# A change to a kernel

A Trainium2 kernel in Tile for eight cores. Each change is traced through the code before it is run; then its result is given, and at the end why.

## The inputs

From the reference program:

~~~python
D_MODEL = 2048
BATCH = 1
SEQ = 256
DEPTH = 1
ATTN_WIDTH = D_MODEL // 2
HEAD_DIM = 64
N_DIFF_HEADS = ATTN_WIDTH // (2 * HEAD_DIM)
SSM_WIDTH = D_MODEL // 2
SSM_GROUP = 16
N_SSM_GROUPS = SSM_WIDTH // SSM_GROUP
SSM_STATE = 64
D_FF = -(-8 * D_MODEL // (3 * 256)) * 256
IN_COLS = 3 * ATTN_WIDTH + SSM_WIDTH + 2 * D_MODEL
Q_BLOCK = 128
EPS = 1e-6
DT_MIN = 1e-3
DT_MAX = 1e-1
NEG_INF = -1e30
kernel_name = "hybrid_diffattn_s5_gated_block"
_first_inputs = setup_float32
_narrow_inputs = setup_float32
~~~

The reference program's inputs, by name, type and shape, before any split over the cores:

~~~text
x: bfloat16 [1, 256, 2048]
w_in: bfloat16 [1, 2048, 8192]
lambda_q1: bfloat16 [1, 64]
lambda_k1: bfloat16 [1, 64]
lambda_q2: bfloat16 [1, 64]
lambda_k2: bfloat16 [1, 64]
subln_w: bfloat16 [1, 128]
ssm_a_re: bfloat16 [1, 64, 64]
ssm_a_im: bfloat16 [1, 64, 64]
ssm_log_dt: bfloat16 [1, 64]
ssm_b_re: bfloat16 [1, 64, 64, 16]
ssm_b_im: bfloat16 [1, 64, 64, 16]
ssm_c_re: bfloat16 [1, 64, 16, 64]
ssm_c_im: bfloat16 [1, 64, 16, 64]
ssm_d: bfloat16 [1, 64, 16]
w_glu: bfloat16 [1, 1024, 1024]
b_glu: bfloat16 [1, 1024]
w_attn_branch: bfloat16 [1, 1024, 2048]
w_ssm_branch: bfloat16 [1, 1024, 2048]
w_out: bfloat16 [1, 2048, 2048]
norm_mix_pre: bfloat16 [1, 2048]
norm_mix_post: bfloat16 [1, 2048]
w_ffn_gate: bfloat16 [1, 2048, 5632]
w_ffn_up: bfloat16 [1, 2048, 5632]
w_ffn_down: bfloat16 [1, 5632, 2048]
norm_ffn_pre: bfloat16 [1, 2048]
norm_ffn_post: bfloat16 [1, 2048]
~~~

## The kernel

This version passes the check below. Parts that the changes do not touch are left out, as marked.

~~~python
import math
from concourse import mybir
import concourse.bass as bass
BF = mybir.dt.bfloat16
F32 = mybir.dt.float32
QDT = mybir.dt.float32
ALU = mybir.AluOpType
ACT = mybir.ActivationFunctionType
AX = mybir.AxisListType
CORES = ("core_a", "core_b", "hbm")
D = 2048
EPS = 1e-6
LAM_INIT = 0.8 - 0.6 * math.exp(-0.3 * 0)
TWO_PI = 6.2831845
MAGIC = 12582912.0
GROUPS = [list(range(8))]
def input_shard_spec():
    last = (None, None, CORES)
    return {
        "w_glu": last,
        "w_attn_branch": last,
        "w_ssm_branch": last,
# ... lines 23 to 37 left out
def kernel(tc, ins, outs):
    nc = tc.nc
    V, S, G, T = nc.vector, nc.scalar, nc.gpsimd, nc.tensor
    sync_dep = mybir.DependencyInfo(mybir.DependencyClass.Sync, mybir.DependencyReason.DATA)
    E_ = mybir.EngineType
    with tc.sbuf_pool(name="sb", bufs=1) as sb, tc.psum_pool(name="ps", bufs=1) as ps, \
# ... lines 44 to 46 left out
        def sbt(shape, dt, name, **kw):
            return cur[0].tile(shape, dt, name=name, **kw)
        def mm():
            return ps.tile([128, 512], F32, name="mm", bufs=6)
        def trp(shape, dt):
            return ps.tile(shape, dt, name="tr", bufs=2)
# ... lines 53 to 74 left out
        def pt(shape, dt, name, **kw):
            return prep.tile(shape, dt, name=name, **kw)
# ... lines 77 to 81 left out
        def xload(n):
            sm.dma_start(out=x_tok[:, :, 512 * n:512 * n + 512], in_=xv[:, :, 512 * n:512 * n + 512])
# ... lines 84 to 86 left out
        G.dma_start(out=vec_s[8:12, :].rearrange("i (g p) -> i g p", g=2),
                    in_=lib_t[0].rearrange("(i g o) -> i g o", g=2, o=1).to_broadcast([4, 2, 64]))
        sm.dma_start(out=vec_s[4:8, :], in_=ins["ssm_a_im"][0].rearrange("(i g) p -> i (g p)", i=4))
        xload(1)
# ... lines 91 to 103 left out
        def wload(out, in_, win=6):
            d = nc.sync.dma_start(out=out, in_=in_)
            if len(wq) >= win:
                tc.add_manual_dep(d.ins, wq[-win].ins.name, sync_dep, reason="window")
            wq.append(d)
            return d
        def gload(out, in_, after, win=3):
            d = wload(out, in_, win)
            tc.add_manual_dep(d.ins, after.ins.name, sync_dep, reason="gate")
            return d
        w_in = sbt([128, 16 * 1024], BF, "w_in", tag="big")
        win = ins["w_in"][0].rearrange("(k p) c -> p k c", p=128)
        def wpart(k0, n):
            return w_in[:, 16 * k0:16 * (k0 + n)].rearrange("p (k c) -> p k c", c=n)
        w_s, w_q, w_k, w_v = (wpart(128 * i, 128) for i in range(4))
        w_ga, w_gs = wpart(512, 256), wpart(768, 256)
        def inload(t, base, n, after=None, **kw):
            for k in range(0, 16, 8):
                src = win[:, k:k + 8, bass.ds(pid * n + base, n)]
                if after is not None:
                    gload(t[:, k:k + 8, :], src, after, **kw)
                else:
                    wload(t[:, k:k + 8, :], src, **kw)
        inload(w_s, 3072, 128)
        ident = sbt([128, 128], BF, "ident")
        ident_f = sbt([128, 128], F32, "ident_f")
        G.memset(ident_f[:], 0.0)
        G.affine_select(out=ident_f[:], in_=ident_f[:], compare_op=ALU.not_equal, fill=1.0, base=0, pattern=[[-1, 128]], channel_multiplier=1)
        with tc.collective(replica_groups=GROUPS, shared_outs=[t[:] for t in shared], sems=20) as cc:
# ... lines 133 to 135 left out
            kk = sbt([128, 41], F32, "kk")
            G.iota(kk[:, 0:9], pattern=[[1, 9]], base=0, channel_multiplier=0, allow_small_or_imprecise_dtypes=True)
            G.iota(kk[:, 9:41], pattern=[[8, 32]], base=0, channel_multiplier=0, allow_small_or_imprecise_dtypes=True)
            for ri, nm in enumerate(("ssm_b_re", "ssm_b_im")):
                G.dma_start(out=b_sb[:, ri], in_=ins[nm][0].rearrange("(i g) p h -> (g p) i h", g=2))
# ... lines 141 to 153 left out
            V.memset(Pexp[:], 0.0)
            V.tensor_copy(ident[:], ident_f[:])
            dmask = sbt([128, 32], F32, "dmask")
            V.tensor_reduce(out=dmask[:], in_=ident_f[:].rearrange("p (i j) -> p j i", i=4), axis=AX.X, op=ALU.add)
# ... lines 158 to 162 left out
            def rsq(o, i):
                G.tensor_tensor(o, i, mhalf[:, 0:o.shape[1]], ALU.pow)
            def cols(vec, n, name):
                p = trp([128, 64], BF)
                T.transpose(p[:, 0:n], vec[:], ident[0:n, 0:n])
                o = sbt([128, n], F32, name)
                V.tensor_copy(o[:], p[:, 0:n])
                return o
            sem = list(cc.sems)
            def gather(dst, src, s, pat="R p f -> S p R f"):
                cc.remote_dma_broadcast_einops(dst, src, remote_sem=s, repeat=pat)
                cc.wait_inc(s, 16, acquire=[dst])
            sq = sbt([128, 2], F32, "sq")
            jx = pt([128, 256], BF, "jx")
            def xtr(n):
                p = ps.tile([128, 4, 256], BF, name="mm", bufs=6)
                for j in range(4):
                    for a in range(2):
                        T.transpose(p[:, j, 128 * a:128 * a + 128], x_tok[:, a, 512 * n + 128 * j:512 * n + 128 * j + 128], ident[:])
                return p
            def xev(p, *ks):
                for k in ks:
                    V.tensor_scalar(xuT[:, k], p[:, k % 4], npre[:, k:k + 1], None, ALU.mult)
            def xev_a(p, *ks):
                for k in ks:
                    S.activation(xuT[:, k], p[:, k % 4], ACT.Copy, scale=npre[:, k:k + 1])
# ... lines 189 to 205 left out
            G.tensor_tensor(mag[:, 2, :], mag[:, 1, :], mag[:, 1, :], ALU.mult)
            G.tensor_tensor(mag[:, 3:5, :], mag[:, 1:3, :], mag[:, 2, :].unsqueeze(1).to_broadcast([128, 2, 4]), ALU.mult)
            G.tensor_tensor(mag[:, 5:9, :], mag[:, 1:5, :], mag[:, 4, :].unsqueeze(1).to_broadcast([128, 4, 4]), ALU.mult)
            G.memset(Kexp[:], 0.0)
            G.memset(Qexp[:, 0], 0.0)
            dec = pt([128, 2, 4, 32], F32, "dec")
            G.tensor_copy(dec[:].rearrange("p r i c -> p i r c"), mag[:, 8, :].unsqueeze(2).unsqueeze(3).to_broadcast([128, 4, 2, 32]))
            G.memset(dec[:, :, :, 0:1], 0.0)
            tw = pt([128, 41, 4], F32, "tw")
            V.tensor_tensor(tw[:], kk[:].unsqueeze(2).to_broadcast([128, 41, 4]), th[:].unsqueeze(1).to_broadcast([128, 41, 4]), ALU.mult)
            npre = cols(vec_n, 17, "npre")
            dcol = npre[:, 16:17]
# ... lines 218 to 222 left out
            V.scalar_tensor_tensor(ang[:].rearrange("p r k i -> p r (k i)"), twm[:].rearrange("p r k i -> p r (k i)"), MAGIC,
                                   twf.unsqueeze(1).to_broadcast([128, 2, 164]), ALU.subtract, ALU.subtract)
            x1 = xtr(1)
            cs = pt([128, 2, 41, 4], F32, "cs")
# ... lines 227 to 230 left out
            pw = pt([128, 2, 9, 4], F32, "pw")
            V.tensor_tensor(pw[:], cs[:, :, 0:9, :], mag[:].unsqueeze(1).to_broadcast([128, 2, 9, 4]), ALU.mult)
            def cmul(eng, o, coef, k0, rr, val, vr):
                eng.tensor_tensor(o[:], coef[:, rr, k0:k0 + 8, :].unsqueeze(3).to_broadcast([128, 8, 4, 16]),
                                  val[:, vr].unsqueeze(1).to_broadcast([128, 8, 4, 16]), ALU.mult)
            def c4(nm, dt_):
                return prep.tile([128, 8, 4, 16], dt_, name=nm, bufs=2)
            x2 = xtr(2)
            c_t = pt([128, 2, 4, 16], F32, "c_t")
            cp = trp([128, 2, 64], F32)
            idg = ident[:].rearrange("p (i g h) -> p g i h", i=4, g=2)
            for g in range(2):
                for r in range(2):
                    T.matmul(cp[64 * g:64 * g + 64, r, :], c_nat[:, r, :], idg[:, g], start=True, stop=True, tile_position=(0, 64 * g))
            x3 = xtr(3)
            S.copy(c_t[:].rearrange("p r i h -> p r (i h)"), cp[:])
            for a in range(2):
                x_i = S.activation(jx[:], xo_sb[:, a], ACT.Square, scale=1.0 / math.sqrt(D), accum_out=sq[:, a:a + 1])
# ... lines 249 to 267 left out
            wload(w_sb[:, 0:4], wsv[:, 0:4], win=3)
            wps = trp([128, 512], F32)
            def warmup(n):
                for i in range(n):
                    T.matmul(wps[:], zrow[:, 0:128], zrow[:], start=True, stop=True)
            warmup(4)
            xev_a(x1, 4, 5, 6, 7)
            xev_a(x2, 8, 9, 10, 11)
# ... lines 276 to 291 left out
            fB = pt([128, 2, 8, 4], F32, "fB")
            V.tensor_tensor(fA[:], pw[:, :, 0:8, :], f_ri[:, 0].unsqueeze(1).unsqueeze(1).to_broadcast([128, 2, 8, 4]), ALU.mult)
            V.tensor_tensor(fB[:], pw[:, :, 0:8, :], f_ri[:, 1].unsqueeze(1).unsqueeze(1).to_broadcast([128, 2, 8, 4]), ALU.mult)
            V.tensor_sub(fp[:, 0], fA[:, 0], fB[:, 1])
            V.tensor_add(fp[:, 1], fA[:, 1], fB[:, 0])
# ... lines 297 to 315 left out
            def proj(w, p, k0=0, k1=16):
                for k in range(k0, k1):
                    T.matmul(p, w[:, k, :], xuT[:, k, :], start=(k == 0), stop=(k == 15))
            def rowbc(col, p):
                T.matmul(p, col.to_broadcast([128, 128]), ident_f[:], start=True, stop=True)
            Pt = pt([128, 2, 8, 128], BF, "Pt")
            def pexp_t(r):
                pp = trp([128, 8, 128], BF)
                for k in range(8):
                    T.transpose(pp[:, k, :], Pexp[:, r, k].rearrange("p i g h -> p (i g h)"), ident[:])
                return pp
            pu = mm()
            proj(w_s, pu[:, 0:256], 0, 12)
            pp0 = pexp_t(0)
            S.copy(Pt[:, 0], pp0[:])
            proj(w_s, pu[:, 0:256], 12, 16)
            for a in range(2):
                rowbc(r0[:, a:a + 1], pu[:, 256 + 128 * a:384 + 128 * a])
            pp1 = pexp_t(1)
            S.copy(Pt[:, 1], pp1[:])
            r0b = sbt([128, 256], F32, "r0b")
            V.tensor_copy(r0b[:], pu[:, 256:512])
# ... lines 338 to 343 left out
            proj(w_q, pq[:, 0:256], 0, 7)
            vfp = trp([128, 64], BF)
            T.transpose(vfp[:, 0:16], vec_f[:], ident[0:16, 0:16])
            Ev = pu[:, 256:512].rearrange("p (r i c) -> p r i c", r=2, i=4)
            umv = umask[:].rearrange("p i (c t) -> p i c t", t=8)
            for r in range(2):
                for k in range(8):
                    T.matmul(Ev[:, r], Pt[:, r, k, :], umv[:, :, :, 7 - k], start=(k == 0), stop=(k == 7), skip_group_check=True)
            c_n = pt([128, 2, 4, 16], F32, "c_n")
            S.activation(c_n[:], c_t[:], ACT.Copy, scale=-1.0)
# ... lines 354 to 367 left out
            S.activation(warm[:], zero1[:], ACT.Exp)
            kp = trp([128, 8, 32], F32)
            T.matmul(kp[:, 0, :], ident[:], dmD[:], start=True, stop=True, skip_group_check=True)
            for k in range(8):
                for i in range(4):
                    for r in range(2):
                        T.matmul(kp[32 * i:32 * i + 32, k, :], Pexp[:, r, k, i].rearrange("p g h -> p (g h)"),
                                 Qexp[:, r, 0, i].rearrange("p g h -> p (g h)"), start=(r == 0 and k > 0), stop=True, tile_position=(0, 32 * i), skip_group_check=True)
            def zev(n, p, *js):
                for j in js:
                    S.activation(zin[:, 4 * n + j], p[:, j], ACT.Copy, scale=npf[:, 4 * n + j:4 * n + j + 1])
            def xnev(n, p, eng=None):
                for j in range(4):
                    k = 4 * n + j
                    if eng is None:
                        S.activation(zin[:, k], p[:, j], ACT.Copy, scale=npf[:, k:k + 1])
                    else:
                        eng.tensor_scalar(zin[:, k], p[:, j], npf[:, k:k + 1], None, ALU.mult)
            xnev(0, x0)
            for i in range(4):
                sl = slice(32 * i, 32 * i + 32)
                S.copy(Kexp[sl, :, sl], kp[sl])
            xnev(1, x1)
            vl = sbt([128, 6], F32, "vl")
# ... lines 392 to 394 left out
            proj(w_q, pq[:, 0:256], 7, 16)
            pk = trp([128, 256], F32)
            proj(w_k, pk[:])
            v_sb = sbt([128, 2, 128], BF, "v_sb")
            def vproj(a):
                pvv = mm()
                for k in range(16):
                    T.matmul(pvv[:, 0:128], xuT[:, k, 128 * a:128 * a + 128], w_v[:, k, :], start=(k == 0), stop=(k == 15))
                return lambda: S.activation(v_sb[:, a], pvv[:, 0:128], ACT.Copy, scale=r0[:, a:a + 1])
            kT = sbt([128, 256], QDT, "kT")
            za = pt([128, 2, 4, 32], F32, "za")
# ... lines 406 to 408 left out
            def rot(t):
                return cs[:, t, 9:41, :].rearrange("p c i -> p i c")
            def both(t):
                return rot(t).unsqueeze(1).to_broadcast([128, 2, 4, 32])
            V.tensor_tensor(za[:], Ev, both(0), ALU.mult)
            V.tensor_tensor(zb[:, 0], Ev[:, 1], rot(1), ALU.mult)
# ... lines 415 to 431 left out
            for k in range(8):
                T.matmul(ypv[:, :, k:8], Kexp[:, k, :], uv[:, :, 0:8 - k], start=(k == 0), stop=True, skip_group_check=True)
            for t in range(8):
                for i in range(4):
                    for r in range(2):
                        T.matmul(ypv[32 * i:32 * i + 32, 1:32, t], Qexp[:, r, t + 1, i].rearrange("p g h -> p (g h)"),
                                 st[:, r, i, 0:31], start=False, stop=True, tile_position=(0, 32 * i), skip_group_check=True)
            ys2 = sbt([128, 256], BF, "ys2")
            gq = sbt([128, 256], F32, "gq")
            GC, GS = 0.044715, math.sqrt(2.0 / math.pi)
# ... lines 442 to 450 left out
            gload(w_sb[:, 4:8], wsv[:, 4:8], ys_i)
            inload(w_gs, 6144, 256, win=3)
            prep_cm.__exit__(None, None, None)
            late_cm = tc.sbuf_pool(name="late", bufs=1, reuse_waits="tile")
            sb = late_cm.__enter__()
            cur[0] = sb
            wf8 = sbt([8, 256], BF, "wf8")
            wfp = sbt([128, 256], BF, "wfp")
            w_ab = sbt([128, 8, 256], BF, "w_ab")
            w_o = sbt([128, 16, 256], BF, "w_o")
            yh = sbt([128, 256], F32, "yh")
            def score(a, c):
                nk = 128 * (a + 1)
                sp = mm()
                sl = slice(64 * c, 64 * c + 64)
                T.matmul(sp[:, 0:nk], qT[sl, 128 * a:128 * a + 128], kT[sl, 0:nk], start=True, stop=True)
                T.matmul(sp[:, 128 * a:nk], ident[:], cmask[:], start=False, stop=True, skip_group_check=True)
                return sp
            def rmax(a, c, sp, mx):
                nk = 128 * (a + 1)
                V.tensor_reduce(out=mx[:, c:c + 1], in_=sp[:, 0:nk], axis=AX.X, op=ALU.max, negate=True)
            mxs = [sbt([128, 2], F32, "mx%d" % a) for a in range(2)]
            def sexp(a, sps, mx):
                nk = 128 * (a + 1)
                sm_ = sb.tile([128, 2], F32, name="sm", bufs=2)
                pe = []
                for c in range(2):
                    e = sb.tile([128, 256], F32, name="pexp", bufs=4)
                    S.activation(e[:, 0:nk], sps[c][:, 0:nk], ACT.Exp, bias=mx[:, c:c + 1], accum_out=sm_[:, c:c + 1])
                    pe.append(e)
                return pe, sm_
            def combine(a, pe, sm_):
                nk = 128 * (a + 1)
                rr = sb.tile([128, 2], F32, name="rr", bufs=2)
                V.reciprocal(rr[:], sm_[:])
                V.tensor_scalar(pe[1][:, 0:nk], pe[1][:, 0:nk], rr[:, 1:2], nlb[:], ALU.mult, ALU.mult)
                am = sb.tile([128, 256], BF, name="am", bufs=2)
                V.scalar_tensor_tensor(am[:, 0:nk], pe[0][:, 0:nk], rr[:, 0:1], pe[1][:, 0:nk], ALU.mult, ALU.add)
                return am
            def amt(a, am):
                aT = sb.tile([128, 2, 128], BF, name="aT", bufs=2)
                tp = trp([128, 2, 128], BF)
                for b in range(a + 1):
                    T.transpose(tp[:, b], am[:, 128 * b:128 * b + 128], ident[:])
                V.tensor_copy(aT[:, 0:a + 1], tp[:, 0:a + 1])
                return aT
            def pv(a, aT):
                op = mm()
                ss = sb.tile([128, 1], F32, name="ss", bufs=2)
                for b in range(a + 1):
                    T.matmul(op[:, 0:128], aT[:, b], v_sb[:, b], start=(b == 0), stop=(b == a))
                jk = sb.tile([128, 256], F32, name="jk", bufs=1)
                S.activation(jk[:, 0:128], op[:, 0:128], ACT.Square, accum_out=ss[:])
                return op, ss
            def yrms(ss):
                V.tensor_scalar(ss[:], ss[:], 1.0 / 128, EPS, ALU.mult, ALU.add)
                rsq(ss[:], ss[:])
            def ynorm(op, ss):
                yn = sb.tile([128, 128], BF, name="yn", bufs=2)
                V.tensor_scalar(yn[:], op[:, 0:128], ss, None, ALU.mult)
                return yn
            yag = sbt([128, 2, 2, 128], BF, "yag")
            def yfin(a, yn):
                tp = trp([128, 128], BF)
                T.transpose(tp[:], yn[:], ident[:])
                return V.tensor_scalar(yag[:, a, 1], tp[:], sub2[:], None, ALU.mult)
            ones_b = sb.tile([128, 1], BF, name="ones_b")
            V.memset(ones_b[:], 1.0)
            sga = sbt([128, 2, 256], F32, "sga")
            sgs = sbt([128, 2, 256], F32, "sgs")
            def gate_mm(w, j, a):
                p = mm()
                ts = slice(128 * a, 128 * a + 128)
                for k in range(16):
                    T.matmul(p[:, 0:128], w[:, k, 128 * j:128 * j + 128], xuT[:, k, ts], start=(k == 0), stop=(k == 15))
                return p
            def gate_ev(s_t, j, a, p):
                ts = slice(128 * a, 128 * a + 128)
                V.tensor_mul(s_t[:, j, ts], p[:, 0:128], r0b[:, ts])
                S.activation(s_t[:, j, ts], s_t[:, j, ts], ACT.Tanh, scale=0.5)
            wav = ins["w_attn_branch"][0].rearrange("(k p) c -> p k c", p=128)
            wload(w_ab[:, 0:4], wav[:, 0:4], win=3)
            v0 = vproj(0)
            s0 = [score(0, c) for c in range(2)]
            for c in range(2):
                rmax(0, c, s0[c], mxs[0])
            e0 = sexp(0, s0, mxs[0])
            v0()
            gA = gate_mm(w_ga, 0, 0)
            lp_b = trp([128, 1], F32)
            T.matmul(lp_b[:], ones_f[0:1, :], nlam[:], start=True, stop=True)
            nlb = sbt([128, 1], F32, "nlb")
            V.tensor_copy(nlb[:], lp_b[:])
            vlp = trp([128, 64], BF)
            T.transpose(vlp[:, 0:6], vec_l[:], ident[0:6, 0:6])
            V.tensor_copy(vl[:], vlp[:, 0:6])
            am0 = combine(0, *e0)
            G.tensor_scalar(yh[:], ys2[:], 0.125, None, ALU.mult)
            G.tensor_tensor(wpn[:], wpo, vl[:, 4:6], ALU.mult)
            hbg = sb.tile([128, 1], F32, name="hbg")
            sub2 = sb.tile([128, 1], F32, name="sub2")
            gB = gate_mm(w_ga, 1, 0)
            aT0 = amt(0, am0)
            s1 = [score(1, 0)]
            o0, ss0 = pv(0, aT0)
            s1.append(score(1, 1))
            V.tensor_scalar(hbg[:], bglu, 0.5, None, ALU.mult)
            V.tensor_scalar(sub2[:], subw, 0.5 * (1.0 - LAM_INIT), None, ALU.mult)
            yrms(ss0)
            rmax(1, 0, s1[0], mxs[1])
            gt = sbt([128, 256], F32, "gt")
            def glu(a):
                p = mm()
                ts = slice(128 * a, 128 * a + 128)
                for k in range(8):
                    T.matmul(p[:, 0:128], w_glu[:, k, :], ev_ys[:, k, ts], start=(k == 0), stop=(k == 7))
                S.activation(gt[:, ts], p[:, 0:128], ACT.Tanh, bias=hbg[:], scale=0.25)
            def yglu(a):
                ts = slice(128 * a, 128 * a + 128)
                return V.scalar_tensor_tensor(yag[:, a, 0], gt[:, ts], 1.0, yh[:, ts], ALU.add, ALU.mult)
            glu(0)
            yn0 = ynorm(o0, ss0[:])
            rmax(1, 1, s1[1], mxs[1])
            e1 = sexp(1, s1, mxs[1])
            yfin(0, yn0)
            y_i = yglu(0)
            gather(ev_y[0], yag[:, 0].rearrange("p c t -> p (c t)"), sem[2])
            gload(w_ab[:, 4:8], wav[:, 4:8], y_i)
            glu(1)
            am1 = combine(1, *e1)
            gate_ev(sga, 0, 0, gA)
            gate_ev(sga, 1, 0, gB)
            gate_ev(sgs, 0, 0, gate_mm(w_gs, 0, 0))
            gate_ev(sgs, 1, 0, gate_mm(w_gs, 1, 0))
            wov = ins["w_out"][0].rearrange("(k p) c -> p k c", p=128)
            wload(w_o[:, 0:8], wov[:, 0:8], win=3)
            wload(w_o[:, 8:16], wov[:, 8:16], win=3)
            sm.dma_start(out=wf8[:], in_=ins["norm_ffn_post"][0].rearrange("(b f) -> b f", b=8))
            w_gu = sbt([128, 16, 1472], BF, "w_gu")
            wgv = ins["w_ffn_gate"][0].rearrange("(k p) c -> p k c", p=128)
            wuv = ins["w_ffn_up"][0].rearrange("(k p) c -> p k c", p=128)
            def guhalf(k, half, after=None):
                o = w_gu[:, k:k + 2, 768 * half:768 * half + 704]
                if after is None:
                    wload(o, (wgv, wuv)[half][:, k:k + 2], win=4)
                else:
                    gload(o, (wgv, wuv)[half][:, k:k + 2], after, win=4)
            def guload(k, after=None):
                guhalf(k, 0, after)
                guhalf(k, 1, after)
            m_own = sbt([128, 2, 2, 128], BF, "m_own")
            def branch(a, w, c, gt_):
                ts = slice(128 * a, 128 * a + 128)
                p = mm()
                for j in range(2):
                    for k in range(8):
                        T.matmul(p[:, 128 * j:128 * j + 128], w[:, k, 128 * j:128 * j + 128], ev_y[a][:, k, 128 * c:128 * c + 128], start=(k == 0), stop=(k == 7))
                V.scalar_tensor_tensor(gt_[:, :, ts], gt_[:, :, ts], 1.0, p[:, 0:256].rearrange("p (j t) -> p j t", j=2), ALU.add, ALU.mult)
            def merge(a):
                ts = slice(128 * a, 128 * a + 128)
                i_ = V.tensor_add(m_own[:, a], sgs[:, :, ts], sga[:, :, ts])
                gather(ev_m[a], m_own[:, a].rearrange("p j t -> p (j t)"), sem[4 + a])
                return i_
            branch(0, w_sb, 0, sgs)
            branch(0, w_ab, 1, sga)
            m_i = merge(0)
            v1 = vproj(1)
            guload(0, m_i)
            aT1 = amt(1, am1)
            v1()
            gA = gate_mm(w_ga, 0, 1)
            o1, ss1 = pv(1, aT1)
            yrms(ss1)
            yglu(1)
            yn1 = ynorm(o1, ss1[:])
            gB = gate_mm(w_ga, 1, 1)
            yfin(1, yn1)
            gather(ev_y[1], yag[:, 1].rearrange("p c t -> p (c t)"), sem[3])
            guhalf(2, 0)
            gate_ev(sga, 0, 1, gA)
            sel = sbt([128, 8, 128], BF, "sel")
            e16 = sbt([128, 16], F32, "e16")
            e8 = sbt([128, 16], F32, "e8")
            bsum = sbt([128, 128], F32, "bsum")
            rep8 = sbt([8, 128], BF, "rep8")
            o_w = sbt([128, 2, 256], BF, "o_w")
            o_msg = sbt([128, 2, 129], F32, "o_msg")
            r1 = sb.tile([128, 2], F32, name="r1")
            r2 = sb.tile([128, 2], F32, name="r2")
            r1b = sb.tile([128, 2], BF, name="r1b")
            r2c = sb.tile([128, 2, 2], BF, name="r2c")
            def u5(k):
                G.tensor_copy(w_gu[:, k:k + 2, 704:768], w_gu[:, k:k + 2, 1408:1472])
            def wout(a):
                msg = o_msg[:, a, 0:128].bitcast(BF)
                owT = sb.tile([128, 2, 128], BF, name="owT", bufs=2)
                osq = sb.tile([128, 2, 128], BF, name="osq", bufs=2)
                ps_ = []
                for j in range(2):
                    p = trp([128, 128], F32)[:] if a else mm()[:, 0:128]
                    for k in range(16):
                        T.matmul(p, w_o[:, k, 128 * j:128 * j + 128], ev_m[a][:, k // 2, (k % 2) * 128:(k % 2) * 128 + 128], start=(k == 0), stop=(k == 15))
                    S.activation(osq[:, j], p, ACT.Square, scale=1.0 / math.sqrt(D))
                    V.tensor_scalar(msg[:, 128 * j:128 * j + 128], p, wpn[:, j:j + 1], None, ALU.mult)
                    ps_.append(p)
                return owT, osq, ps_
            def ostat(a, owT, osq, ps_):
                st_ = trp([128, 1], F32)
                for j in range(2):
                    T.matmul(st_[:], osq[:, j], ones_b[:], start=(j == 0), stop=(j == 1))
                i_ = V.tensor_scalar(o_msg[:, a, 128:129], st_[:], EPS / 8, None, ALU.add)
                gather(ev_o[a], o_msg[:, a], sem[6 + a])
                for j in range(2):
                    S.activation(owT[:, j], ps_[j], ACT.Copy, scale=wpo[:, j:j + 1])
                return i_
            def otok(a, owT):
                tp = trp([128, 256], BF)
                for j in range(2):
                    T.transpose(tp[:, 128 * j:128 * j + 128], owT[:, j], ident[:])
                return V.tensor_copy(o_w[:, a], tp[:])
            def zstats(a):
                V.tensor_reduce(out=r1[:, a:a + 1], in_=ev_o[a][:, :, 128:129].rearrange("p r s -> p s r"), axis=AX.X, op=ALU.add)
                rsq(r1b[:, a:a + 1], r1[:, a:a + 1])
                rsq(r1[:, a:a + 1], r1[:, a:a + 1])
            def rowbc_b(p, *cs):
                for i, c in enumerate(cs):
                    T.matmul(p, c.to_broadcast([128, 128]), ident[:], start=(i == 0), stop=(i == len(cs) - 1))
            def zrow_(a):
                p = trp([128, 128], F32)
                rowbc_b(p[:], r1b[:, a:a + 1])
                rb = sb.tile([128, 128], BF, name="rb", bufs=2)
                V.tensor_copy(rb[:], p[:])
                return rb
            def zfill(a, rb, *parts):
                ts = slice(128 * a, 128 * a + 128)
                evo = ev_o[a][:, :, 0:128].bitcast(BF)
                for k0, n in parts:
                    tz = sb.tile([128, 4, 128], BF, name="tz", bufs=2)
                    V.tensor_tensor(tz[:, 0:n].rearrange("p (r j) t -> p r j t", j=2), evo[:, k0 // 2:(k0 + n) // 2].rearrange("p r (j t) -> p r j t", j=2),
                                    rb[:].unsqueeze(1).unsqueeze(1).to_broadcast([128, n // 2, 2, 128]), ALU.mult)
                    V.tensor_tensor(zin[:, k0:k0 + n, ts], zin[:, k0:k0 + n, ts], tz[:, 0:n], ALU.add)
            r2b = sb.tile([128, 256], F32, name="r2b")
            h_msg = sb.tile([128, 256], F32, name="h_msg")
            h_st = sb.tile([128, 2], F32, name="h_st")
            def hown(a):
                hf = sb.tile([128, 256], F32, name="jk", bufs=1)
                V.scalar_tensor_tensor(hf[:], o_w[:, a], r1[:, a:a + 1], xo_sb[:, a], ALU.mult, ALU.add)
                G.tensor_copy(h_msg[:, 128 * a:128 * a + 128].bitcast(BF), hf[:])
                return S.activation(hf[:], hf[:], ACT.Square, scale=1.0 / math.sqrt(D), accum_out=h_st[:, a:a + 1])
            hid = sb.tile([128, 6, 256], BF, name="hid")
            acc = []
            def gu(j, k, t0=0, t1=256):
                rhs = zin[:, k, t0:t1]
                if j < 5:
                    for h in range(2):
                        c0 = 768 * h + 128 * j
                        T.matmul(acc[j][:, 256 * h + t0:256 * h + t1], w_gu[:, k, c0:c0 + 128], rhs, start=(k == 0 and h == 0 and t0 == 0), stop=True, skip_group_check=True)
                else:
                    T.matmul(acc[5][:, t0:t1], w_gu[:, k, 640:768], rhs, start=(k == 0 and t0 == 0), stop=True, skip_group_check=True)
            def gus(k0, k1, t0=0, t1=256):
                for k in range(k0, k1):
                    for j in range(6):
                        gu(j, k, t0, t1)
            gate_ev(sga, 1, 1, gB)
            w0 = wout(0)
            guhalf(2, 1, ostat(0, *w0))
            guhalf(4, 0)
            u5(0)
            G.memset(sel[:], 0.0)
            V.tensor_copy(rep8[:].rearrange("p (t b) -> p t b", b=8), ident[0:8, 0:8].unsqueeze(1).to_broadcast([8, 16, 8]))
            V.tensor_reduce(out=e16[:], in_=ident_f[:].rearrange("p (r t) -> p t r", r=8), axis=AX.X, op=ALU.add)
            V.tensor_reduce(out=e8[:], in_=ident_f[:].rearrange("p (t b) -> p t b", b=8), axis=AX.X, op=ALU.add)
            V.tensor_scalar(bsum[:].rearrange("p (t b) -> p t b", b=8), e8[:].unsqueeze(2).to_broadcast([128, 16, 8]), 1.0 / D, None, ALU.mult)
            for b in range(8):
                V.tensor_copy(sel[:, b].rearrange("p (t c) -> p t c", c=8)[:, :, b:b + 1], e16[:].unsqueeze(2))
            for j in range(2):
                gate_ev(sgs, j, 1, gate_mm(w_gs, j, 1))
            zstats(0)
            branch(1, w_sb, 0, sgs)
            branch(1, w_ab, 1, sga)
            guhalf(4, 1, merge(1))
            guload(6)
            guload(8)
            p = trp([128, 256], F32)
            T.matmul(p[:], rep8[:], wf8[:], start=True, stop=True)
            S.copy(wfp[:], p[:])
            rb0 = zrow_(0)
            wps = trp([128, 512], F32)
            warmup(4)
            zfill(0, rb0, (0, 2))
            u5(2)
            zfill(0, rb0, (2, 2), (4, 4), (8, 4), (12, 4))
            acc += [mm() for _ in range(6)]
            K1, KA, KB = 4, 10, 8
            gus(0, K1, 0, 128)
            u5(4)
            w1 = wout(1)
            gus(K1, K1 + 1, 0, 128)
            guload(10, ostat(1, *w1))
            for k in range(12, 16, 2):
                guload(k)
            gus(K1 + 1, K1 + 2, 0, 128)
            otok(0, w0[0])
            u5(6)
            u5(8)
            hown(0)
            gus(K1 + 2, 8, 0, 128)
            zstats(1)
            gus(8, 9, 0, 128)
            rb1 = zrow_(1)
            gus(9, KA, 0, 128)
            zfill(1, rb1, (0, 2), (2, 2), (4, 4))
            otok(1, w1[0])
            h_i = hown(1)
            gather(ev_r[:], h_st[:], sem[14])
            w_d_t = sbase.tile([128, 16 * 1024], BF, name="w_d", tag="big")
            w_d = w_d_t[:, 0:6 * D].rearrange("p (j c) -> p j c", c=D)
            wdv = ins["w_ffn_down"][0]
            for j in range(5):
                gload(w_d[:, j, :], wdv[j * 128:(j + 1) * 128, :], h_i, win=3)
            for n in range(2):
                wload(w_d[64 * n:64 * n + 64, 5, :].rearrange("p (b m c) -> p b m c", m=2, c=512)[:, :, n],
                      wdv[640:704, :].rearrange("p (b m c) -> p b m c", m=2, c=512)[:, :, n], win=3)
            cc.remote_dma_broadcast_einops(ev_ht[:], h_msg[:], remote_sem=sem[8], rearrange="R (S p) f -> S (p R) f")
            cc.wait_inc(sem[8], 16, acquire=[ev_ht[:]])
            zfill(1, rb1, (8, 4), (12, 4))
            for k in range(10, 16, 2):
                u5(k)
            gus(0, KB, 128, 256)
            S.activation(warm[:], zero1[:], ACT.Silu)
            V.tensor_reduce(out=r2[:], in_=ev_r[:].rearrange("p r s -> p s r"), axis=AX.X, op=ALU.add)
            V.tensor_scalar(r2[:], r2[:], EPS, None, ALU.add)
            rsq(r2[:], r2[:])
            G.tensor_copy(r2c[:, 0], r2[:])
            G.tensor_tensor(r2c[:, 1], r2[:], r2c[:, 0], ALU.subtract)
            fpart = [sb.tile([128, 4, 512], BF, name="fpart", bufs=2) for _ in range(2)]
            def r2row(a):
                p = trp([128, 128], F32)
                rowbc_b(p[:], r2c[:, 0, a:a + 1], r2c[:, 1, a:a + 1])
                S.copy(r2b[:, 128 * a:128 * a + 128], p[:])
            def hid_half(a, k0, j0=0, j1=6, side={}, pre=int):
                ts = slice(128 * a, 128 * a + 128)
                tu = slice(256 + 128 * a, 384 + 128 * a)
                pend = []
                def hmul(n, j, pu_, uu):
                    V.tensor_mul(hid[0:n, j, ts], pu_, uu[0:n])
                    if n == 64:
                        V.tensor_mul(hid[64:128, j, ts], pu_, uu[0:n])
                for j in range(j0, j1):
                    for k in range(k0, 16):
                        gu(j, k, 128 * a, 128 * a + 128)
                    if j == j0:
                        pre()
                    if j < 5:
                        n, pg_, pu_ = 128, acc[j][:, ts], acc[j][:, tu]
                    else:
                        n, pg_, pu_ = 64, acc[5][0:64, ts], acc[5][64:128, ts]
                    gg = sb.tile([128, 128], F32, name="gg", bufs=2)
                    uu = sb.tile([128, 128], F32, name="uu", bufs=2)
                    tt = sb.tile([128, 128], F32, name="tt", bufs=2)
                    V.tensor_mul(gg[0:n], pg_, r2b[0:n, ts])
                    S.activation(tt[0:n], gg[0:n], ACT.Silu)
                    G.tensor_mul(uu[0:n], tt[0:n], r2b[0:n, ts])
                    pend.append((n, j, pu_, uu))
                    if j > j0:
                        hmul(*pend.pop(0))
                    side.get(j, int)()
                hmul(*pend.pop(0))
            def down(a, p, c0, c1, js, first=None, last=None):
                b5 = 64 * (c0 // 512 % 2)
                for j in js:
                    rows = slice(0, 128) if j < 5 else slice(b5, b5 + 64)
                    T.matmul(p[:, 0:c1 - c0], hid[rows, j, 128 * a:128 * a + 128], w_d[rows, j, c0:c1],
                             start=(j == first), stop=(j == last))
            def r2rows():
                r2row(0)
                r2row(1)
            hid_half(0, KA, pre=r2rows)
            hid_half(1, KB, 0, 1)
            def p0(n, t):
                def go(js, **kw):
                    down(0, t[:], 512 * n, 512 * n + 512, js, **kw)
                return go
            for n in (0, 2):
                ta, tb = trp([128, 512], F32), trp([128, 512], F32)
                na, nb = p0(n, ta), p0(n + 1, tb)
                na((0, 1, 2, 3), first=0)
                if n == 0:
                    nb((0, 1), first=0)
                na((4,))
                na((5,), last=5)
                nb((5,), first=5 if n else None)
                S.copy(fpart[0][:, n], ta[:])
                nb((0, 1, 2, 3, 4) if n else (2, 3, 4), last=4)
                V.tensor_copy(fpart[0][:, n + 1], tb[:])
            cc.remote_dma_broadcast_einops(ev_ya[:], fpart[0][:].rearrange("p n (s f) -> p (n s) f", s=2), remote_sem=sem[9],
                                           rearrange="R (S t) b f -> S (t b) R f")
            cc.wait_inc(sem[9], 16, acquire=[ev_ya[:]])
            fp1 = fpart[1][:].rearrange("p n f -> p (n f)")
            def send(c0, c1, s_):
                cc.remote_dma_broadcast_einops(ev_f1[:, c0:c1], fp1[:, c0:c1], remote_sem=s_, rearrange="R (S t) f -> S (R t) f")
                cc.wait_inc(s_, 16, acquire=[ev_f1[:, c0:c1]])
            def last1(a, f):
                s1 = sb.tile([128, 1], F32, name="s1", bufs=2)
                fo = sb.tile([128, 256], BF, name="fo", bufs=2)
                fw = sb.tile([128, 256], F32, name="fw", bufs=2)
                S.activation(fo[:], f, ACT.Square, accum_out=s1[:])
                V.tensor_mul(fw[:], f, wfp[:])
                return s1, fw
            def last2(a, s1, fw):
                om = sb.tile([128, 256], BF, name="om", bufs=2)
                r3 = sb.tile([128, 1], F32, name="r3", bufs=2)
                p = trp([128, 1], F32)
                T.matmul(p[:], bsum[:], s1[:], start=True, stop=True)
                if a:
                    S.activation(r3[:], p[:], ACT.Sqrt, bias=epsc[:])
                    V.reciprocal(r3[:], r3[:])
                else:
                    V.tensor_scalar(r3[:], p[:], EPS, None, ALU.add)
                    rsq(r3[:], r3[:])
                V.scalar_tensor_tensor(om[:], fw[:], r3[:], ev_h[:, a], ALU.mult, ALU.add)
                return om
            def store_g(a, om, *cuts):
                for (p0, p1), s_ in cuts:
                    gather(ev_out[a][p0:p1], om[p0:p1], s_)
            def store_d(a, *cuts, after=None):
                ov = outs[0][0, 128 * a:128 * a + 128].rearrange("(r t) (b f) -> (t b) r f", r=8, b=8)
                for (p0, p1), s_ in cuts:
                    d = nc.sync.dma_start(out=ov[p0:p1], in_=ev_out[a][p0:p1])
                    if after is not None:
                        tc.add_manual_dep(d.ins, after.ins.name, sync_dep, reason="gate")
            f0 = sb.tile([128, 256], F32, name="f0")
            def fsum(i):
                cs_ = slice(64 * i, 64 * i + 64)
                V.tensor_reduce(out=f0[:, cs_], in_=ev_ya[:, :, cs_].rearrange("p r f -> p f r"), axis=AX.X, op=ALU.add)
            f4 = sb.tile([128, 4, 64], F32, name="f4")
            def fpool(i):
                if i == 0:
                    G.tensor_tensor(f4[:], ev_ya[:, 0:4, 192:256], ev_ya[:, 4:8, 192:256], ALU.add)
                else:
                    G.tensor_tensor(f4[:, 0:2], f4[:, 0:2], f4[:, 2:4], ALU.add)
                    G.tensor_tensor(f0[:, 192:256], f4[:, 0], f4[:, 1], ALU.add)
            def side(i):
                return lambda: (fsum(i), fpool(i) if i < 2 else None)
            hid_half(1, KB, 1, 6, {3: side(0), 4: side(1), 5: side(2)})
            l0 = last1(0, f0[:])
            S.activation(warm[:], zero1[:], ACT.Sqrt)
            pn = [mm() for _ in range(5)]
            for n in range(2):
                down(1, pn[n], 512 * n, 512 * n + 512, (0, 1, 2, 3), first=0)
            down(1, pn[0], 0, 512, (4,))
            om0 = last2(0, *l0)
            down(1, pn[1], 512, 1024, (4,))
            for n in range(2):
# ... lines 905 to 909 left out
            store_g(0, om0, cut0[0])
            S.copy(fpart[1][:, 0], pn[0][:])
            V.tensor_copy(fpart[1][:, 1], pn[1][:])
            send(0, 1024, sem[10])
            store_g(0, om0, cut0[1])
            down(1, *last[0], (0, 1, 2, 3, 4), last=4)
            S.copy(fpart[1][:, 2], pn[2][:])
            send(1024, 1536, sem[11])
            down(1, *last[1], (0, 1, 2, 3, 4), last=4)
            S.copy(fp1[:, 1536:1920], pn[3][:, 0:384])
            down(1, *last[2], (0, 1, 2, 3, 4), last=4)
            b_i = V.tensor_copy(fp1[:, 1920:2048], pn[4][:, 0:128])
# ... lines 922 to 932 left out
~~~

## The check

Each version is built for the chip and then run in the instruction-level simulator with its race detector on. The run must end, and the outputs must be finite and agree with the reference within bounds. A version can fail by a data race, a semaphore race, a deadlock, NaN or inf, wrong values, a read of memory that it has not written, or a refusal by the build. The simulator fills memory that was never written with NaN and refuses most reads of bytes that still belong to an earlier tile. Tile gives a tile its slot at its first write; tiles of one tag take their slots in the order in which the code first writes them, while other ready work may be reordered; a deadlock over slots is found when the kernel is built.

## Change 1, to the kernel above

~~~diff
--- before.py
+++ after.py
@@ -599,12 +599,15 @@
                 guhalf(k, 0, after)
                 guhalf(k, 1, after)
             m_own = sbt([128, 2, 2, 128], BF, "m_own")
-            def branch(a, w, c, gt_):
+            def branch(a, w, c, gt_, mid=int, post=int):
                 ts = slice(128 * a, 128 * a + 128)
                 p = mm()
                 for j in range(2):
                     for k in range(8):
+                        if (j, k) == (0, 5):
+                            mid()
                         T.matmul(p[:, 128 * j:128 * j + 128], w[:, k, 128 * j:128 * j + 128], ev_y[a][:, k, 128 * c:128 * c + 128], start=(k == 0), stop=(k == 7))
+                post()
                 V.scalar_tensor_tensor(gt_[:, :, ts], gt_[:, :, ts], 1.0, p[:, 0:256].rearrange("p (j t) -> p j t", j=2), ALU.add, ALU.mult)
             def merge(a):
                 ts = slice(128 * a, 128 * a + 128)
@@ -624,6 +627,7 @@
             yglu(1)
             yn1 = ynorm(o1, ss1[:])
             gB = gate_mm(w_ga, 1, 1)
+            gC = gate_mm(w_gs, 0, 1)
             yfin(1, yn1)
             gather(ev_y[1], yag[:, 1].rearrange("p c t -> p (c t)"), sem[3])
             guhalf(2, 0)
@@ -712,46 +716,43 @@
                     for j in range(6):
                         gu(j, k, t0, t1)
             gate_ev(sga, 1, 1, gB)
+            gate_ev(sgs, 0, 1, gC)
+            V.tensor_copy(rep8[:].rearrange("p (t b) -> p t b", b=8), ident[0:8, 0:8].unsqueeze(1).to_broadcast([8, 16, 8]))
             w0 = wout(0)
+            p = trp([128, 256], F32)
+            T.matmul(p[:], rep8[:], wf8[:], start=True, stop=True)
+            S.copy(wfp[:], p[:])
             guhalf(2, 1, ostat(0, *w0))
             guhalf(4, 0)
             u5(0)
             G.memset(sel[:], 0.0)
-            V.tensor_copy(rep8[:].rearrange("p (t b) -> p t b", b=8), ident[0:8, 0:8].unsqueeze(1).to_broadcast([8, 16, 8]))
             V.tensor_reduce(out=e16[:], in_=ident_f[:].rearrange("p (r t) -> p t r", r=8), axis=AX.X, op=ALU.add)
             V.tensor_reduce(out=e8[:], in_=ident_f[:].rearrange("p (t b) -> p t b", b=8), axis=AX.X, op=ALU.add)
             V.tensor_scalar(bsum[:].rearrange("p (t b) -> p t b", b=8), e8[:].unsqueeze(2).to_broadcast([128, 16, 8]), 1.0 / D, None, ALU.mult)
             for b in range(8):
                 V.tensor_copy(sel[:, b].rearrange("p (t c) -> p t c", c=8)[:, :, b:b + 1], e16[:].unsqueeze(2))
-            for j in range(2):
-                gate_ev(sgs, j, 1, gate_mm(w_gs, j, 1))
+            gate_ev(sgs, 1, 1, gate_mm(w_gs, 1, 1))
             zstats(0)
+            otok(0, w0[0])
             branch(1, w_sb, 0, sgs)
-            branch(1, w_ab, 1, sga)
-            guhalf(4, 1, merge(1))
-            guload(6)
+            rb0 = []
+            branch(1, w_ab, 1, sga, mid=lambda: rb0.append(zrow_(0)), post=lambda: zfill(0, rb0[0], (0, 2)))
+            guhalf(4, 1)
+            guload(6, merge(1))
             guload(8)
-            p = trp([128, 256], F32)
-            T.matmul(p[:], rep8[:], wf8[:], start=True, stop=True)
-            S.copy(wfp[:], p[:])
-            rb0 = zrow_(0)
-            wps = trp([128, 512], F32)
-            warmup(4)
-            zfill(0, rb0, (0, 2))
             u5(2)
-            zfill(0, rb0, (2, 2), (4, 4), (8, 4), (12, 4))
+            zfill(0, rb0[0], (2, 2), (4, 4), (8, 4), (12, 4))
             acc += [mm() for _ in range(6)]
-            K1, KA, KB = 4, 10, 8
+            K1, KA, KB = 5, 10, 8
+            u5(4)
             gus(0, K1, 0, 128)
-            u5(4)
             w1 = wout(1)
             gus(K1, K1 + 1, 0, 128)
             guload(10, ostat(1, *w1))
             for k in range(12, 16, 2):
                 guload(k)
+            u5(6)
             gus(K1 + 1, K1 + 2, 0, 128)
-            otok(0, w0[0])
-            u5(6)
             u5(8)
             hown(0)
             gus(K1 + 2, 8, 0, 128)
~~~

### Trace

1. The diff, in order.
 - `branch` gains `mid` and `post` hooks. `mid` is called before the k=5 matmul of j=0; `post` is called before the closing `scalar_tensor_tensor`.
 - `gC = gate_mm(w_gs, 0, 1)` is issued before `yfin(1, yn1)`: one `mm` tile is written earlier.
 - `gate_ev(sgs, 0, 1, gC)`, the `rep8` copy and the `wfp` matmul and copy (one `tr` tile) move up around `wout(0)`.
 - The two-trip `gate_ev(sgs, j, 1, ...)` loop shrinks to j=1.
 - `otok(0, w0[0])` moves up to follow `zstats(0)` (one `tr` tile).
 - `zrow_(0)` (`tr`, `rb`) and the first `zfill` (`tz`, `zin[:, 0:2, 0:128]`) move inside `branch(1, w_ab, 1, sga)`.
 - The `merge(1)` gate moves from `guhalf(4, 1)` to `guload(6)`.
 - The second `wps` tile and its `warmup(4)` go.
 - `K1` becomes 5; `u5(4)` and `u5(6)` move earlier.

2. Hooks. `mid=int, post=int` makes `int()` the no-op, which returns 0. Both `branch(0, ...)` calls and `branch(1, w_sb, 0, sgs)` therefore issue the former instructions. In the last call the pair (0, 5) occurs once in 16 trips, so `rb0` gets exactly one entry. `post` runs after both loops, so `rb0[0]` exists in the hook, and also at the later `zfill(0, rb0[0], (2, 2), ...)`.

3. Does the `zrow_` matmul damage the open sum in `branch`? At (0, 5) the group in columns 0:128 of `p` has five matmuls in it. `zrow_` writes `trp([128, 128], F32)`, a tile of another tag. The Trainium skill's PSUM page limits what `first_mm` clears to the 2 KiB bank and quadrants of its own output. `mm` takes 6 banks (2 KiB each) and `tr` takes 2, so the banks differ and the sum survives. Interleaved open groups in different banks also stand without `skip_group_check` in `na((0, 1, 2, 3), first=0)`, `nb((0, 1), first=0)`, `na((4,))`, so a builder check against them is contradicted by the version that passes.

4. The `mm` ring of 6, by first write: `v1`, `gA`, `o1`, `gB`, `gC`, then `wout(0)` j=0 and j=1, `gate_mm(w_gs, 1, 1)`, two `branch` tiles, six `acc` tiles.
 - `gC` is the fifth and `wout(0)` j=0 the sixth.
 - `wout(0)` j=1 needs the release of `v1`, read by `v1()` before `gA` is even issued.
 - `gate_mm(w_gs, 1, 1)` follows `o1`, read by the Square and `ynorm`.
 - The branches follow `gA` (read by `gate_ev(sga, 0, 1, gA)`) and `gB` (read by `gate_ev(sga, 1, 1, gB)`).
 - `acc[0]` follows `gC`, read by `gate_ev(sgs, 0, 1, gC)`. `acc[1]` and `acc[2]` follow the `wout(0)` pair, last read by the `owT` activations in `ostat(0, *w0)`. `acc[3]` to `acc[5]` follow the gate and the branches.

 Every release is traced before the write that needs it, and none reads `acc`. Could another order of releases change this? Slots come from a free set, and none of these reads waits on the tile that needs its slot, so there is no cycle.

5. The `tr` ring of 2, by first write: `amt(1)`, `yfin(1)`, the `wfp` tile, `st_` of `ostat(0)`, `otok(0)`, `zrow_(0)`, two of `wout(1)`, `st_` of `ostat(1)`, `zrow_(1)`, `otok(1)`.
 - The `wfp` tile is freed by `S.copy(wfp[:], p[:])`, before `ostat(0)`.
 - `otok(0)` needs the `wfp` slot, and `zrow_(0)` needs that of `st_`, read by the `V.tensor_scalar` into `o_msg`.
 - `wout(1)` needs the slots of `otok(0)` and `zrow_(0)`, freed by the copies to `o_w` and `rb`.

 The tight place is `ostat(1)`: both slots hold `ps_` when `st_` is to be written, and the last reads are `S.activation(owT[:, j], ps_[j], ...)`, traced after it. Those activations read only `ps_` and `wpo`, on another engine, and do not need `st_`. They can finish first, so the matmul merely waits. The diff adds no user between `wout(1)` and that `st_`.

6. Operands that move.
 - `rep8` is written from `ident` before the matmul that reads it. `wf8` was loaded by `sm.dma_start(out=wf8[:], ...)` well before. K=8, output [128, 256] fp32 is 1 KiB, inside one bank. `wfp` is first read in `last1`.
 - `otok(0)` reads `owT`, written in `ostat(0)`, which precedes it. `hown(0)` reads `o_w` afterwards.
 - `gC` reads `w_gs` and `xuT`, already read by `gate_mm(w_gs, 0, 0)`. The tile `w_d` that takes tag `big` is first written much later.
 - `sgs[:, 0, 128:256]` from `gC` and `sgs[:, 1, 128:256]` from the remaining call both precede `branch(1, w_sb, 0, sgs)`. Both halves are covered once.

7. `zrow_(0)` inside the branch reads `r1b[:, 0:1]`, written by `rsq` in `zstats(0)`, traced before. `zfill` reads `ev_o[0]`, covered by `cc.wait_inc(s, 16, acquire=[dst])` of `ostat(0)`. It updates `zin[:, 0:2, 0:128]`, filled by `xnev(0, x0)`. The vector work before the closing `scalar_tensor_tensor` needs only `rb`, whose source is the mid-loop matmul, so no wait runs backwards within the core.

8. Across cores: TensorE now waits for all cores' `o_msg` of half 0 before finishing `branch(1, w_ab, ...)`, hence before `merge(1)`. Can some core withhold that message until it gets `merge(1)`? `ostat(0)` needs `wout(0)`, which needs `ev_m[0]`, gathered in `merge(0)`; neither needs half 1 of `m`. The gather order by semaphore stays `sem[3]`, `sem[6]`, `sem[5]`, `sem[7]`, with the same single wait on each. The graph is acyclic and no semaphore gains a second meaning.

9. The gate: `guhalf(4, 1)` loses its `after`; it still has the window dependency and writes `w_gu[:, 4:6, 768:1472]`, for which no earlier reader exists: `u5(0)` reads k=0..1 and is the only copy before it. `guload(6, merge(1))` evaluates `merge(1)` first and then gates both halves on a vector instruction. Nothing `merge(1)` needs lies behind that load: its inputs are `ev_y[1]`, `w_sb`, `w_ab`, the gates and, in engine order, the `zrow_`/`zfill` work of step 7.

10. `K1 = 5`, by trips.
 - `gus(0, 5, 0, 128)`: k=0..1 use `u5(0)`, k=2..3 `u5(2)`, and k=4 reads `w_gu[:, 4, 640:768]`, whose 704:768 part is written by `u5(4)`, now placed ahead.
 - `gus(5, 6)` is k=5, same copy.
 - `u5(6)` now stands before `gus(6, 7)`; `gus(7, 8)` uses it too.
 - `u5(8)` precedes `gus(8, 9)` and `gus(9, 10)`.

 Together k=0..9 run once each, matching `hid_half(0, KA, ...)`, which starts at 10. Start is keyed to k == 0 and t0 == 0, so it is unchanged. Does `u5(6)` block GpSimd before something `merge(1)` or `ostat(1)` needs? Its input loads wait only on `merge(1)`, and `rsq` of `zstats(0)` is earlier. `u5(4)` precedes `wout(1)` through TensorE order, and its load waits on nothing later.

11. Removed warm-up: `warmup` uses the name `wps`, now bound to the first tile only. The printed code calls it just once, beside that tile. Lines 905-909 and 922-932 are left out, so a call there cannot be excluded; nothing printed suggests one. The matmuls on `zrow` fed no result.

12. Weighing. No printed line loses its writer, its wait or its slot. The riskiest new access is `zrow_(0)` in the middle of an open accumulation, which also makes TensorE's half 1 matmuls depend on the half-0 exchange. It closes with the `tr` bank of `p = trp([128, 128], F32)` and with `zstats(0)` traced before `branch(1, ...)`. The residual risk is a slot deadlock or a builder check on hidden lines. The forecast is a pass.

Verdict before the run: it passes the check (chance of passing: 88 in 100).

### Result

The version passed the check.

## Why change 1 passed

A near version read memory that it had not written, or went out of bounds:

~~~text
concourse.bass_interp.WorkerFailure: Worker process crashed during simulation: 1 (exit code 1), 2 (exit code 1), 3 (exit code 1), 4 (exit code 1), 5 (exit code 1), 6 (exit code 1), 7 (exit code 1), 8 (exit code 1)
Worker 1 raised RuntimeError: Attempt to read data for sbuf tensor w_gu_879 (id: 127) accessed memory that's potentially conflicting with
- st_566 (line 76, id: 92)
(The other workers' errors are in this exception's `raised`, and on stderr.)
~~~

From that version to this one:

~~~diff
--- before.py
+++ after.py
@@ -605,7 +605,7 @@
                 for j in range(2):
                     for k in range(8):
+                        if (j, k) == (0, 5):
+                            mid()
                         T.matmul(p[:, 128 * j:128 * j + 128], w[:, k, 128 * j:128 * j + 128], ev_y[a][:, k, 128 * c:128 * c + 128], start=(k == 0), stop=(k == 7))
-                    if j == 0:
-                        mid()
                 post()
                 V.scalar_tensor_tensor(gt_[:, :, ts], gt_[:, :, ts], 1.0, p[:, 0:256].rearrange("p (j t) -> p j t", j=2), ALU.add, ALU.mult)
@@ -628,4 +628,5 @@
             yn1 = ynorm(o1, ss1[:])
             gB = gate_mm(w_ga, 1, 1)
+            gC = gate_mm(w_gs, 0, 1)
             yfin(1, yn1)
             gather(ev_y[1], yag[:, 1].rearrange("p c t -> p (c t)"), sem[3])
@@ -716,4 +717,5 @@
                         gu(j, k, t0, t1)
             gate_ev(sga, 1, 1, gB)
+            gate_ev(sgs, 0, 1, gC)
             V.tensor_copy(rep8[:].rearrange("p (t b) -> p t b", b=8), ident[0:8, 0:8].unsqueeze(1).to_broadcast([8, 16, 8]))
             w0 = wout(0)
@@ -730,14 +732,12 @@
             for b in range(8):
                 V.tensor_copy(sel[:, b].rearrange("p (t c) -> p t c", c=8)[:, :, b:b + 1], e16[:].unsqueeze(2))
-            for j in range(2):
-                gate_ev(sgs, j, 1, gate_mm(w_gs, j, 1))
+            gate_ev(sgs, 1, 1, gate_mm(w_gs, 1, 1))
+            zstats(0)
             otok(0, w0[0])
-            zstats(0)
             branch(1, w_sb, 0, sgs)
             rb0 = []
             branch(1, w_ab, 1, sga, mid=lambda: rb0.append(zrow_(0)), post=lambda: zfill(0, rb0[0], (0, 2)))
-            merge(1)
             guhalf(4, 1)
-            guload(6)
+            guload(6, merge(1))
             guload(8)
             u5(2)
@@ -745,6 +745,6 @@
             acc += [mm() for _ in range(6)]
             K1, KA, KB = 5, 10, 8
+            u5(4)
             gus(0, K1, 0, 128)
-            u5(4)
             w1 = wout(1)
             gus(K1, K1 + 1, 0, 128)
@@ -752,6 +752,6 @@
             for k in range(12, 16, 2):
                 guload(k)
+            u5(6)
             gus(K1 + 1, K1 + 2, 0, 128)
-            u5(6)
             u5(8)
             hown(0)
~~~

The place most easily broken is the 64-column gap in `w_gu`. The loads fill columns 0:704 and 768:1472; columns 704:768 are written only by `u5(k)`, which copies 1408:1472 for k and k+1. The j=5 matmul in `gu` reads `w_gu[:, k, 640:768]`, so each `u5` must be traced before the first matmul on its k.

With `K1` raised from 4 to 5, `gus(0, K1, 0, 128)` reaches k=4, and `gus(K1 + 1, K1 + 2, 0, 128)` becomes k=6. This version puts `u5(4)` before the first call and `u5(6)` before the other, so both reads follow their copies.

The near version also has `K1` at 5, but traces `u5(4)` after `gus(0, K1, 0, 128)` and `u5(6)` after `gus(6, 7)`. Its message names a read of `w_gu_879` that meets `st_566`: bytes the new tile had not yet written. The message gives no k; k=4 is likely, being traced first, and the k=6 read is a second fault of the same kind.

The kernel before the change had the same `u5` order around `gus`, but `K1` = 4 protected it: `gus(0, 4)` stopped at k=3, and k=6 waited for `gus(K1 + 2, 8)`.

The rule comes from the check's text and the message: most reads must not meet bytes that still belong to an earlier tile, and the matmul's read of `w_gu` here is one of them.

On a chip. No chip run of this version is shown, and a pass in the simulator leaves that open.

The trace in hindsight. The forecast was right. Step 10 decided it, with `w_gu[:, 4, 640:768]` and the two moved copies. Step 12 ranked `zrow_(0)` inside the open sum as riskiest instead.

False in step 10: "Its input loads wait only on `merge(1)`"; `wload` also ties each to the load four back, with `win=4`. False in step 7: the work before the closing instruction "needs only `rb`"; `zfill` also reads `ev_o[0]` and `zin`, as that step itself says earlier. Too broad in step 12: "No printed line loses its writer, its wait or its slot"; `guhalf(4, 1)` loses its gate on `merge(1)`, as step 9 says, though no earlier reader needed it.

The pass settles the doubts about a slot deadlock, a cross-core cycle and a builder check on the interleaved group. Step 11 rested partly on left-out lines, where a later `warmup` could not be excluded.

To carry over. When a loop bound such as `K1` grows in a kernel whose operand is filled partly by a separate copy, list the k values of each call and check that the copy for each is traced before it.
